# A change to a kernel

A Trainium2 kernel in raw Bass. Each change is traced through the code before it is run; then its result is given, and at the end why.

## The inputs

From the reference program:

~~~python
D_MODEL = 2048
BATCH = 1
SEQ = 256
DEPTH = 1
DEC_BATCH = 8
DEC_SEQ = 8
PAST_LEN = 1024
PAGE_SIZE = 128
HEAD_DIM = 64
RW_WIDTH = D_MODEL // 2
RW_HEADS = RW_WIDTH // HEAD_DIM
AT_WIDTH = D_MODEL - RW_WIDTH
AT_HEADS = AT_WIDTH // HEAD_DIM
MIX_WIDTH = RW_WIDTH + AT_WIDTH
DECAY_LORA = 64
ICLR_LORA = 64
GATE_LORA = 128
GN_EPS = 64e-5
IDX_HEADS = 16
IDX_DIM = 64
TOPK_MAX = 256
Q_BLOCK = 128
N_BUCKETS = 32
MAX_DISTANCE = 128
MEM_TOKENS = 256
X_HEADS = 4
X_HEAD_DIM = 128
X_WIDTH = X_HEADS * X_HEAD_DIM
N_GROUPS = 4
EXPERTS_PER_GROUP = 8
N_EXPERTS = N_GROUPS * EXPERTS_PER_GROUP
TOP_K_EXPERT = 2
D_EXPERT = 512
MOE_BLOCK = 64
NORM_EPS = 1e-6
RW_SPLITS = [RW_WIDTH, 2 * RW_WIDTH, 3 * RW_WIDTH, 3 * RW_WIDTH + DECAY_LORA, 3 * RW_WIDTH + DECAY_LORA + ICLR_LORA]
RW_PROJ = 3 * RW_WIDTH + DECAY_LORA + ICLR_LORA + GATE_LORA
AT_PROJ = 3 * AT_WIDTH + IDX_HEADS * IDX_DIM + IDX_DIM + IDX_HEADS
PROJ_WIDTH = RW_PROJ + AT_PROJ
~~~

The reference program's inputs, by name, type and shape:

~~~text
x_prompt: float32 [1, 256, 2048]
x_sample: float32 [8, 8, 2048]
mem_prompt: float32 [1, 256, 2048]
cache_k: float32 [1, 80, 128, 16, 64]
cache_v: float32 [1, 80, 128, 16, 64]
cache_idx_k: float32 [1, 80, 128, 64]
page_table: int32 [8, 8]
state_wkv: float32 [1, 8, 16, 64, 64]
state_shift: float32 [1, 8, 3328]
cache_mem_k: float32 [1, 8, 256, 4, 128]
cache_mem_v: float32 [1, 8, 256, 4, 128]
g_mix: float32 [1, 2048]
w_in: float32 [1, 2048, 7504]
mu_shift: float32 [1, 3328]
rw_w0: float32 [1, 1024]
rw_w2: float32 [1, 64, 1024]
rw_a0: float32 [1, 1024]
rw_a2: float32 [1, 64, 1024]
rw_g2: float32 [1, 128, 1024]
rw_kk: float32 [1, 1024]
rw_ka: float32 [1, 1024]
rw_rk: float32 [1, 16, 64]
rw_ln_g: float32 [1, 1024]
rw_ln_b: float32 [1, 1024]
w_out: float32 [1, 2048, 2048]
g_cross: float32 [1, 2048]
g_mem: float32 [1, 2048]
w_cq: float32 [1, 2048, 512]
w_ck: float32 [1, 2048, 512]
w_cv: float32 [1, 2048, 512]
w_co: float32 [1, 512, 2048]
g_ffn: float32 [1, 2048]
w_rg: float32 [1, 2048, 4]
b_rg: float32 [1, 4]
w_re: float32 [1, 2048, 32]
b_re: float32 [1, 32]
w_e1: float32 [1, 32, 2048, 512]
w_e3: float32 [1, 32, 2048, 512]
w_e2: float32 [1, 32, 512, 2048]
rel_bias: float32 [32, 16]
g_final: float32 [2048]
~~~

## The kernel

This version passes the check below. Parts that the changes do not touch are left out, as marked.

~~~python
import math
from contextlib import ExitStack
import numpy as np
import concourse.bass as bass
from concourse import mybir
F32 = mybir.dt.float32
I32 = mybir.dt.int32
ALU = mybir.AluOpType
ACT = mybir.ActivationFunctionType
AXX = mybir.AxisListType.X
P = 128
D = 2048
KT = D // P
SP_, SS = 256, 64
TOK = SP_ + SS
DB, T = 8, 8
TILES = [(0, 128), (128, 128), (256, 64)]
HD = 64
NH = 16
HP = NH // 2
RWT = 26
RWP = RWT * P
ATC = 4176
ATT = 33
# ... lines 25 to 31 stand in the diff
XW, XH, MEM = 512, 4, 256
NE, NG, EPG, DE = 32, 4, 8, 512
EPS = 1e-6
SLOTS = 64
RING = 6
GN_EPS = 64e-5
TOPK_P, TOPK_S = 64, 256
REV = 1536
PRM_ORDER = [("mu_shift", 26), ("g_mix", 16), ("rw_w0", 8), ("rw_a0", 8), ("rw_kk", 8), ("rw_ka", 8), ("rw_rk", 8),
             ("rw_ln_g", 8), ("rw_ln_b", 8), ("g_cross", 16), ("PAD", 14), ("g_ffn", 16), ("g_mem", 16)]
PRM = {}
_at = 0
for _n, _k in PRM_ORDER:
    PRM[_n] = (_at, _k)
    _at += _k
PRM_GROUPS = (P - PRM.pop("PAD")[1], _at - P)
def consts():
    p = np.arange(P)
    out = {}
    ident = np.eye(P, dtype=np.float32)
    bones = (p[:, None] // HD == p[None, :] // HD).astype(np.float32)
    def chunk_masks(m, c):
        s, t = np.arange(m)[:, None], np.arange(m)[None, :]
        same = s // c == t // c
        return np.stack([same & (s < t), same & (s <= t)], 1), same & (t < s)
    ab16, lo16 = chunk_masks(64, CP)
    ab8, lo8 = chunk_masks(64, CS)
# ... lines 59 to 69 stand in the diff
        where[n] = (at, a.shape[1])
        at += a.shape[1]
        parts.append(a)
    out["c_main"] = np.ascontiguousarray(np.concatenate(parts, 1))
    to_head = np.stack([2 * j + p[:, None] // HD == np.arange(NH)[None, :] for j in range(HP)], 1)
    out["c_heads"] = np.ascontiguousarray(np.concatenate([to_head.reshape(P, -1), pad(to_head.transpose(2, 1, 0))], 1).astype(np.float32))
    q = np.arange(2 * P)
    cn = np.where(np.arange(SP_)[None, :] <= q[:, None], 0, NEG).reshape(2, P, SP_).transpose(1, 0, 2)
    bq = np.arange(SS)
    cns = np.where((bq[:, None] // T == bq[None, :] // T) & (bq[None, :] % T <= bq[:, None] % T), 0, NEG)
    hq = np.arange(P)
    rep = np.stack([(bq[:, None] // T == b) & (bq[:, None] % T == hq[None, :] % T) for b in range(DB)], 1)
    reph = np.zeros((P, P))
    reph[64:80] = np.arange(NH)[:, None] == hq[None, :] // T
    dqq = hq[:, None] % T == bq[None, :] % T
    at, parts = 0, []
    for n, a in [("cn", cn), ("cns", pad(cns)), ("rep", pad(rep)), ("reph", reph), ("dqq", dqq), ("iota", p[:, None])]:
        a = a.reshape(P, -1).astype(np.float32)
        where[n] = (at, a.shape[1])
        at += a.shape[1]
        parts.append(a)
    out["c_dsa"] = np.ascontiguousarray(np.concatenate(parts, 1))
    at, parts = 0, []
    for n, a in [("ones", np.ones((P, P))), ("upto", p[:, None] <= p[None, :]), ("iota_slots", np.broadcast_to(np.arange(SLOTS), (P, SLOTS)))]:
        a = a.reshape(P, -1).astype(np.float32)
# ... lines 95 to 97 left out
    out["c_moe"] = np.ascontiguousarray(np.concatenate(parts, 1))
    dist = np.maximum(PAST + T - 1 - np.arange(REV), 0)
    far = 16 + (np.log(np.maximum(dist, 1).astype(np.float32) / np.float32(16)) / np.float32(np.log(8.0)) * np.float32(16)).astype(np.int32)
    bucket = np.where(dist < 16, dist, np.minimum(far, 31))
    out["c_bkt"] = (np.arange(32)[:, None] == bucket[None, :]).astype(np.float32)
# ... lines 103 to 108 left out
def view(flat, at, *dims, rows=P):
    letters = "abcdef"[:len(dims)]
    z = flat[0:rows, at:at + math.prod(dims)]
    return z.rearrange(f"p ({' '.join(letters)}) -> p {' '.join(letters)}", **dict(zip(letters[1:], dims[1:]))) if len(dims) > 1 else z
def build(nc, I, O, C):
    st = ExitStack()
    with st:
# ... lines 116 to 121 left out
        cw = lambda n: cm[:, CW[n][0]:CW[n][0] + CW[n][1]]
# ... lines 123 to 126 left out
        xf = x1[:, :, :].rearrange("p t d -> p (t d)")
# ... lines 128 to 133 left out
        with ExitStack() as work_scope:
            work = work_scope.enter_context(nc.sbuf_tensor("work", [P, 16384], F32))
            wf = work[:, :]
            A = {"xf": xf, "wf": wf, "x1": x1, "s_rv": sems.lasting("bias_rows_out"), "s_aop": sems.lasting("prompt_attention_out"),
# ... lines 138 to 140 left out
            with ExitStack() as tmp:
# ... lines 142 to 146 left out
                S.update(vtp=view(xf, 0, 2, AT), aop=view(xf, 2048, HP, SP_), ikw=view(xf, 5632, 3, 80), fa=view(wf, 0, ATT, TOK), ik2=view(wf, 10560, TOK),
                         iqs=view(wf, 10880, DB, HP, 2, T), wts=view(wf, 11904, 576), nm=view(wf, 12480, 2, SP_))
# ... lines 149 to 158 left out
            with ExitStack() as tmp:
                al = lambda n, s, d=F32: tmp.enter_context(nc.sbuf_tensor(n, s, d))
                R = {"t": [al(f"t{i}", [P, HP, TOK])[:, :, :] for i in range(1, 7)] + [al("ar", [P, 2, HP, TOK])], **A}
# ... lines 162 to 213 left out
def norm_to_features(ph, tag, x, sizes, gain, ht, wait_x, tb, scratch, out=None, by_row=False):
    nc, pool_dma_sem, sem, bank, cm, cw, pcol, prm, fr, retire = ph
# ... lines 216 to 228 left out
    def dve(v):
        v.memset(eps, EPS).then_inc(eps_set, 1)
        def scale(t):
# ... lines 232 to 235 left out
            src, dst = x[:m, t, :], out[:m, t, :]
            if by_row:
                src, dst = src.rearrange("m (p k) -> m k p", p=P), dst.rearrange("m (k p) -> m k p", p=P)
            v.tensor_scalar(dst, src, stats[:m, 3, t:t + 1], None, ALU.mult).then_inc(hrm, 1)
        scale(0)
        for t, m in enumerate(sizes):
            for q in range(KT // 4):
# ... lines 243 to 245 left out
                v.tensor_tensor(ht[:, 4 * q:4 * q + 4, 128 * t:128 * t + m],
                                bank[tb[q % 2]][:, 0:4 * m].rearrange("p (a m) -> p a m", a=4),
                                gain[:, 4 * q:4 * q + 4].unsqueeze(2).to_broadcast([P, 4, m]), ALU.mult).then_inc(tpr, 1)
# ... lines 249 to 261 left out
PCH = 256
IQ0, K0, V0, Q0 = 1, 9, 17, 25
FILL_SELECT, FILL_PROMPT, FILL_PROMPT0 = KT * (ATT - K0), 112, 16
class Projection:
    def __init__(self, sems, bank, w, ht, fa, fr, win):
# ... lines 267 to 272 left out
        self.dst = [fa[:80, 32, :]] + [fa[:, i, :] for i in at_tiles[1:]] + [fr[:, i, :] for i in range(RWT)]
        self.width = [80] + [P] * (self.n - 1)
        self.cols = [(RWP + 4096, 80)] + [(RWP + P * i, PCH) for i in at_tiles[1::2]] + [(P * i, PCH) for i in range(0, RWT, 2)]
# ... lines 276 to 278 left out
    def free_chunks(self, tiles):
        last = lambda c: max(n for n in range(self.n) if self.chunk[n] == c)
        return len([c for c in range(len(self.cols)) if c < 2 or last(c - 2) < tiles])
    def load(self, sp, upto):
        while self.sp_at < min(upto, len(self.cols)):
# ... lines 284 to 286 left out
            col, width = self.cols[c]
            sp.dma_start(self.w[:, c % 2, :, 0:width], self.win[:, :, col:col + width]).then_inc(self.s_w[c % 2], 16)
# ... lines 289 to 304 left out
    def take(self, a, upto):
        while self.act_at < min(upto, self.n):
            n = self.act_at
            a.wait_ge(self.made, n + 1)
            a.activation(self.dst[n], self.bank[self.bank_no[n]][:self.width[n], 0:TOK], ACT.Copy).then_inc(self.taken, 1)
            self.act_at += 1
def project(ph, I, C, pj, rev_d, tp_d, bs_d, S):
    nc, pool_dma_sem, sem, bank, cm, cw, pcol, prm, fr, retire = ph
    ht, ss, cd, pti, ki, ci = S["ht"], S["ss"], S["cd"], S["pti"], S["ki"], I["cache_idx_k"][0]
    frf = fr[:, :, :].rearrange("p n c -> p (n c)")
    x = view(S["wf"], 0, 3, D)
# ... lines 316 to 340 left out
    with nc.Block() as block:
        @block.sync
        def _(sp):
# ... lines 344 to 356 left out
            sp.dma_start(pti[:, :], I["page_table"].rearrange("b n -> (b n)").unsqueeze(0)).then_inc(s_pt, 16)
# ... lines 358 to 415 left out
MEMX, MEMW, MEMT = 3200, (7296, 0), 11392
def load_recurrent_constants(sp, I, C, S):
    wf, s_lora = S["wf"], S["s_lora"]
    sp.dma_start(view(wf, LORA["w2a2"], NH * HD, rows=64), I["rw_w2"][0]).then_inc(s_lora, 16)
    sp.dma_start(wf[64:P, LORA["w2a2"]:LORA["w2a2"] + NH * HD], I["rw_a2"][0]).then_inc(s_lora, 16)
    sp.dma_start(view(wf, LORA["heads"], CONSTS["c_heads"].shape[1]), C["c_heads"]).then_inc(s_lora, 16)
    sp.dma_start(view(wf, MEMX, 2, D), I["mem_prompt"][0].rearrange("(t p) d -> p t d", p=P)).then_inc(S["s_memx"], 16)
    sp.dma_start(view(wf, LORA["g2"], NH * HD), I["rw_g2"][0]).then_inc(s_lora, 16)
def load_memory_weights(sp, I, S, c):
    dst = view((S["wf"], S["xf"])[c % 2], MEMW[c % 2], KT, PCH)
    src = I[("w_ck", "w_cv")[c // 2]][0].rearrange("(kt p) n -> p kt n", p=P)[:, :, PCH * (c % 2):PCH * (c % 2) + PCH]
    sp.dma_start(dst, src).then_inc(S["s_wm"][c % 2], 16)
def rwkv_prepare(ph, I, O, C, mkv_d, R):
    nc, pool_dma_sem, sem, bank, cm, cw, pcol, prm, fr, retire = ph
# ... lines 430 to 435 left out
    w2a2, g2, heads = view(wf, LORA["w2a2"], NH * HD), view(wf, LORA["g2"], NH * HD), view(wf, LORA["heads"], CONSTS["c_heads"].shape[1])
    mx, mw, mt = view(wf, MEMX, 2, D), [view((wf, R["xf"])[i], MEMW[i], KT, PCH) for i in range(2)], view(wf, MEMT, KT, MEM)
    mkv = view(R["xf"], 4096, 2, 2, XW)
# ... lines 439 to 451 left out
    bc = lambda name, n=8: pcol(name)[:, 0:n].unsqueeze(2).to_broadcast([P, n, TOK])
    with nc.Block() as block:
# ... lines 454 to 466 left out
        def _(v):
# ... lines 468 to 481 left out
            d(v.tensor_scalar(t1, t1, -float(np.exp(-0.5)), None, ALU.mult))
# ... lines 483 to 487 left out
            for j in range(HP):
                ins = v.tensor_tensor_scan(t3[:, j, :], cw("scan"), t1[:, j, :], 0.0, ALU.mult, ALU.add)
# ... lines 490 to 500 left out
            for src, dst in ((t4, t1), (kk, t2)):
                for a, b, c in ((0, SP_, CP), (SP_, TOK, CS)):
                    n = (b - a) // c
                    cut = lambda z: z[:, :, a:b].rearrange("p h (n c) -> p h n c", c=c)
                    end = t6[:, :, a + c - 1:b:c].unsqueeze(3).to_broadcast([P, HP, n, c])
                    d(v.tensor_tensor(cut(dst), cut(src), end, ALU.mult))
        @block.scalar
        def _(a):
            a.activation(fr[0:64, 24, :], fr[0:64, 24, :], ACT.Tanh).then_inc(squashed, 1)
            a.activation(fr[:, 25, :], fr[:, 25, :], ACT.Sigmoid).then_inc(squashed, 1)
            def take(n, dst, func, bias=0.0):
                a.wait_ge(z_made, n + 1)
                a.activation(dst, bank[n % 4][:, 0:TOK], func, **({} if func == ACT.Copy else {"bias": bias})).then_inc(z_read, 1)
# ... lines 514 to 603 left out
                    lhs, rhs = {"decay": (w2a2[0:64, c], fr[0:64, 24, :]), "iclr": (w2a2[64:P, c], fr[64:P, 24, :]),
                                "bonus": (cw("bones"), t5[:, j, :]),
                                "gate": (g2[:, c], fr[:, 25, :])}[kind]
                    if n >= 4:
                        e.wait_ge(z_read, n - 3)
                    e.matmul(bank[n % 4][:, 0:TOK], lhs, rhs, start=True, stop=True).then_inc(z_made, 1)
                    n += 1
                    memory({"decay": 0, "iclr": 2, "bonus": 1, "gate": 1}[kind])
            memory(KT * 8 - at[0])
def rwkv_core(ph, I, O, ao_d, R):
    nc, pool_dma_sem, sem, bank, cm, cw, pcol, prm, fr, retire = ph
    t1, t2, t3, t4, t5, t6, ar = R["t"]
    yt = t3
    kk, vv = fr[:, 8:16, :], fr[:, 16:24, :]
    with ExitStack() as tmp:
        al = lambda n, s, d=F32: tmp.enter_context(nc.sbuf_tensor(n, s, d))
        sta = al("sta", [P, 4, HD])
        ends = al("ends", [P, HP, SP_ // CP + 8])
    wf, xf = R["wf"], R["xf"]
# ... lines 623 to 629 stand in the diff
    so = t6f[0:HD, 16 * HD:32 * HD].rearrange("p (s a x) -> p s a x", s=2, a=4)
    stb = t6f[:, 32 * HD:36 * HD].rearrange("p (a i) -> p a i", a=4)
    stt = t6f[:, 36 * HD:40 * HD].rearrange("p (a i) -> p a i", a=4)
    ends_ready = sem("ends_ready")
    tm_made, tm_read, ab_made, ab_read = sem("tm_made"), sem("tm_read"), sem("ab_made"), sem("ab_read")
    akv_made, x_begun, xm_made, x_added = sem("akv_made"), sem("x_begun"), sem("xm_made"), sem("x_added")
    sq_made, sq_read, bv_spread, w_spread = sem("sq_made"), sem("sq_read"), sem("bv_spread"), sem("w_spread")
    map_made, map_read, add_read, qy_read = sem("map_made"), sem("map_read"), sem("add_read"), sem("qy_read")
    qy_made, add_made = sem("qy_made"), sem("add_made")
    st_ready, ser_made, y_read, si_turned = sem("state_ready"), sem("step_made"), sem("y_read"), sem("si_turned")
    si_in = [sem("si_in0"), sem("si_in1")]
# ... lines 641 to 652 stand in the diff
    EXPORTS = [(hg, b) for hg in range(2) for b in list(range(DB)) + [None]]
    def quads():
        k = 0
        for gi, (hg, ti) in enumerate(GROUPS):
            t0, m = TILES[ti]
            for q in range(1 if ti == 2 else 2):
                yield k, 2 * gi + q, gi, hg, ti, t0, m, q, 4 * hg + 2 * q
                k += 1
    def taken(buf, f, ti, i):
        if ti == 2:
            return buf[:, f // 2 % 2, 2 * (f % 2) + i, :, :].unsqueeze(2)
        return buf[:, f // 2 % 2, 2 * (f % 2):2 * (f % 2) + 2, E * i:E * i + E, :]
    def counts():
        xs, sq = [0], [0]
        for k, f0, gi, hg, ti, t0, m, q, hp in quads():
            xs.append(xs[-1] + NIT[ti])
            sq.append(sq[-1] + 2 * NIT[ti] - 3)
        return xs, sq
    def places(ti, q, spot):
        return (2 * spot, 2 * spot + 1) if ti == 2 else (8 * q + spot,)
    def parts(gi, place):
        if gi == 0:
            return
        hg, ti = GROUPS[gi - 1]
# ... lines 677 to 684 left out
        elif odd and c % (CP // 16) == CP // 16 - 1:
            yield "step", gi - 1, c // (CP // 16)
# ... lines 687 to 689 left out
    with nc.Block() as block:
# ... lines 691 to 698 left out
                    sp.dma_start(si[:, n % 2, :, :], I["state_wkv"][0, b, 8 * hg:8 * hg + 8].rearrange("h i j -> i h j")).then_inc(si_in[n % 2], 16)
                    n += 1
            nq = len(list(quads()))
            sp.wait_ge(ab_made, 6 * nq)
            sp.dma_start(fr[:, 8:16, :], ao_d).then_inc(R["s_ao"], 16)
            sp.wait_ge(qy_made, nq)
            load_high_rows(sp, I, R, 0)
            retire(sp)
        @block.gpsimd
        def _(g):
            n = [0]
            def send(gi, places):
                for place in places:
                    for part, cg, c in parts(gi, place):
                        if part != "export":
                            continue
                        hg, b = EXPORTS[n[0]]
                        n[0] += 1
                        g.wait_ge(so_read, n[0])
# ... lines 718 to 727 stand in the diff
                            ins = g.tensor_tensor(dst[:, v_, :, :], tms[:, v_, col, :].unsqueeze(1).to_broadcast([P, 8, HD]), em, ALU.mult)
                            if v_ % 2:
# ... lines 730 to 739 stand in the diff
        def _(a):
            ns = 0
            n = [0]
            def chain(gi, place):
                for part, cg, c in parts(gi, place):
                    if part == "export":
                        a.wait_ge(so_turned, n[0] + 1)
                        if n[0] >= 2:
                            a.wait_ge(so_out[n[0] % 2], 16 * (n[0] // 2))
                        a.activation(so[:, n[0] % 2, :, :], bank[CHB][:HD, :].rearrange("i (a x) -> i a x", a=4), ACT.Copy).then_inc(so_read, 1)
                        n[0] += 1
            for k, f0, gi, hg, ti, t0, m, q, hp in quads():
                for p_ in range(2):
                    a.wait_ge(tm_made, 2 * k + p_ + 1)
                    if k:
                        a.wait_ge(qy_made, k)
                    a.activation(tm[:, p_, :, :], bank[p_][:, :].rearrange("t (c x) -> t c x", c=4), ACT.Copy).then_inc(tm_read, 1)
                a.wait_ge(tm_read, 2 * k + 2)
                if ti == 2:
                    a.activation(xx[:, :, 0:HD], tms[:, :, 0, :], ACT.Copy).then_inc(x_begun, 1)
                else:
                    a.activation(xx[:, :, 0:HD], tm[:, :, 0, :].rearrange("t a (p j) -> t a p j", p=2), ACT.Copy).then_inc(x_begun, 1)
                for place in places(ti, q, 0):
                    chain(gi, place)
                a.wait_ge(akv_made, k + 1)
                a.activation(xx[:, :, HD:P], bank[0][:, 0:4 * HD].rearrange("t (h j) -> t h j", h=4), ACT.Copy).then_inc(x_begun, 1)
                nit = NIT[ti]
                for it in range(nit - 1):
                    if it < 3:
                        for place in places(ti, q, it + 1):
                            chain(gi, place)
                    for half in range(2 if it < nit - 2 else 1):
                        a.wait_ge(sq_made, ns + 1)
                        a.activation(pw[:, it % 2, half, :, 0:SS], bank[SQB[it][half]][:, 0:4 * SS].rearrange("t (h s) -> t h s", h=4),
                                     ACT.Copy).then_inc(sq_read, 1)
                        ns += 1
                for spot in range(min(nit, 4), 6):
                    for place in places(ti, q, spot):
                        chain(gi, place)
                for f in range(f0, f0 + (2 if ti == 2 else 1)):
                    a.wait_ge(map_made, f + 1)
                    for i in range(2):
                        ins = a.activation(taken(mts, f, ti, i), bank[MAPB[i]][:, 0:(8 if ti == 2 else 2 * E) * HD].rearrange("p (a b j) -> p a b j", a=(8 if ti == 2 else 2), j=HD), ACT.Copy)
                    ins.then_inc(map_read, 1)
                for place in places(ti, q, 6) + places(ti, q, 7):
                    chain(gi, place)
            for place in range(16):
                chain(NGR, place)
        @block.vector
        def _(v):
            d = chain_of(v, cch)
            n = {"step": 0, "ready": 0, "load": 0, "export": 0}
            v.tensor_copy(ends[:, :, 0:SP_ // CP], t6[:, :, CP - 1:SP_:CP]).then_inc(ends_ready, 1)
            v.tensor_copy(ends[:, :, SP_ // CP:], t6[:, :, SP_ + CS - 1::CS]).then_inc(ends_ready, 1)
            v.wait_ge(ends_ready, 2)
            def chain(gi, place):
                for part, cg, c in parts(gi, place):
                    hg, ti = GROUPS[cg]
                    t0, _ = TILES[ti]
                    C = CP if ti < 2 else CS
# ... lines 800 to 803 left out
                    if part == "load" or (ti == 0 and c == 0):
                        if n["export"]:
                            v.wait_ge(so_turned, n["export"])
                        if part == "load":
                            n["load"] += 1
                            v.wait_ge(si_turned, n["load"])
                            v.tensor_copy(sta[:, :, :], bank[CHB][:, 4 * CP:4 * CP + 4 * HD].rearrange("p (a i) -> p a i", a=4)).then_inc(st_ready, 1)
# ... lines 811 to 816 left out
                    end = ends[:, 4 * hg:4 * hg + 4, t0 // CP + c].unsqueeze(2).to_broadcast([P, 4, HD])
# ... lines 818 to 821 left out
                    dst = sta if ti < 2 else stb
                    if ti == 2 and n["export"]:
                        v.wait_ge(so_turned, n["export"])
                    v.tensor_tensor(dst[:, :, :], stt[:, :, :], bank[CHB][:, 4 * CP:4 * CP + 4 * HD].rearrange("p (a i) -> p a i", a=4), ALU.add).then_inc(st_ready, 1)
# ... lines 826 to 830 left out
            for k, f0, gi, hg, ti, t0, m, q, hp in quads():
                two = cw("ab16" if ti < 2 else "ab8").rearrange("s (a t) -> s a t", a=2)
                low = cw("lo16" if ti < 2 else "lo8")
                for i in range(2 if ti == 2 else 0):
                    v.wait_ge(ab_made, 6 * k + 2 * i + 2)
                    v.tensor_tensor((ab, ak)[i][:, :, :, 0:m], bank[2 + 2 * i][:, :].rearrange("s (h a t) -> s h a t", h=4, a=2),
                                    two.unsqueeze(1).to_broadcast([P, 4, 2, m]), ALU.mult).then_inc(ab_read, 2)
                if ti == 2:
                    v.wait_ge(ab_made, 6 * k + 6)
                    v.tensor_tensor(a1[:, :, 0:m], bank[6][:, 0:4 * m].rearrange("s (h t) -> s h t", h=4),
                                    low.unsqueeze(1).to_broadcast([P, 4, m]), ALU.mult).then_inc(ab_read, 2)
                for i in range(4 if ti < 2 else 0):
                    v.wait_ge(ab_made, 6 * k + i + 1)
                    dst = (ab, ak)[i // 2]
                    v.tensor_tensor(dst[:, i % 2::2, :, 0:SS],
                                    bank[2 + i][:, 0:4 * SS].rearrange("s (h a t) -> s h a t", h=2, a=2),
                                    two.unsqueeze(1).to_broadcast([P, 2, 2, SS]), ALU.mult).then_inc(ab_read, 1)
                for i in range(2 if ti < 2 else 0):
                    v.wait_ge(ab_made, 6 * k + 5 + i)
                    v.tensor_tensor(a1[:, i::2, 0:SS], bank[(6, 1)[i]][:, 0:2 * SS].rearrange("s (h t) -> s h t", h=2),
                                    low.unsqueeze(1).to_broadcast([P, 2, SS]), ALU.mult).then_inc(ab_read, 1)
                for place in places(ti, q, 0):
                    chain(gi, place)
                v.wait_ge(x_begun, 2 * k + 2)
                nit = NIT[ti]
                for it in range(nit):
                    v.wait_ge(xm_made, x_at[k] + it + 1)
                    v.tensor_tensor(xx[:, :, :], xx[:, :, :], bank[it % 2][:, :].rearrange("t (h x) -> t h x", h=4), ALU.add).then_inc(x_added, 1)
                    if it < 4:
                        for place in places(ti, q, it + 1):
                            chain(gi, place)
                    v.wait_ge(x_added, x_at[k] + it + 1)
# ... lines 863 to 874 stand in the diff
                for f in range(f0, f0 + nf):
                    v.wait_ge(add_made, f + 1)
                    for i in range(2):
                        ins = v.tensor_copy(taken(nns, f, ti, i), bank[ADDB[i]][:, 0:(8 if ti == 2 else 2 * E) * HD].rearrange("p (a b j) -> p a b j", a=(8 if ti == 2 else 2), j=HD))
                    ins.then_inc(add_read, 1)
                for place in places(ti, q, 6):
                    chain(gi, place)
                v.wait_ge(qy_made, k + 1)
                if ti == 2:
                    v.tensor_tensor(qys[:, gi % 2, 0, :, 0:m], bank[QYB][:, 0:4 * m].rearrange("p (a t) -> p a t", a=4), ar[:, 1, hp:hp + 4, t0:t0 + m],
                                    ALU.add).then_inc(qy_read, 2)
                    v.tensor_copy(qys[:, gi % 2, 1, :, 0:m], bank[QYB][:, 4 * m:8 * m].rearrange("p (a t) -> p a t", a=4)).then_inc(qy_read, 2)
                for r in range(2 if ti < 2 else 0):
                    part, got = slice(SS * r, SS * r + SS), bank[QYH[r]][:, 0:4 * SS].rearrange("p (b a t) -> p b a t", b=2, a=2)
                    v.tensor_tensor(qys[:, gi % 2, 0, 2 * q:2 * q + 2, part], got[:, 0], ar[:, 1, hp:hp + 2, t0 + SS * r:t0 + SS * r + SS], ALU.add)
                    v.tensor_copy(qys[:, gi % 2, 1, 2 * q:2 * q + 2, part], got[:, 1]).then_inc(qy_read, 1)
                for place in places(ti, q, 7):
                    chain(gi, place)
                v.wait_ge(add_read, f0 + nf)
                v.wait_ge(qy_read, 2 * f0 + 2 * nf)
# ... lines 895 to 897 left out
        def _(e):
            n = {"step": 0, "ready": 0, "load": 0, "export": 0}
            half = lambda z, h: z[HD * (h % 2):HD * (h % 2) + HD]
            def chain(gi, place):
                for part, cg, c in parts(gi, place):
                    hg, ti = GROUPS[cg]
                    C = CP if ti < 2 else CS
# ... lines 905 to 916 left out
                    if part == "load":
                        nb = n["load"]
                        e.wait_ge(si_in[nb % 2], 16 * (nb // 2 + 1))
                        for p_ in range(4):
                            ins = e.transpose(bank[CHB][:, 4 * CP + p_ * HD:4 * CP + (p_ + 1) * HD],
# ... lines 922 to 925 left out
                    elif part == "step":
                        for p_ in range(4):
                            for h in (0, 1):
                                e.matmul(half(bank[CHB][:, 4 * CP + p_ * HD:4 * CP + (p_ + 1) * HD], h), half(mts[:, buf, p_, c, :], h),
                                         half(sta[:, p_, :], h), start=True, stop=True)
                        for p_ in range(4):
                            for h in (0, 1):
                                ins = e.matmul(half(bank[CHB][:, p_ * C:(p_ + 1) * C], h), half(sta[:, p_, :], h),
                                               half(qys[:, buf, 0, p_, C * c:C * (c + 1)], h), start=True, stop=True)
# ... lines 935 to 943 left out
            for k, f0, gi, hg, ti, t0, m, q, hp in quads():
                tok = slice(t0, t0 + m)
                cols = lambda h: slice(HD * (h % 2), HD * (h % 2) + HD)
                for b in range(2):
                    for i, src in enumerate((ar[:, 0], t1, t2, vv)):
                        if ti < 2:
                            ins = e.transpose(bank[b][:, i * P:(i + 1) * P], src[:, hp + b, tok], ident)
                        else:
                            for p_ in (2 * b, 2 * b + 1):
                                for r in (0, 1):
                                    c = HD * (4 * (p_ % 2) + i)
                                    ins = e.matmul(half(bank[b][:, c:c + HD], r), half(src[:, hp + p_, tok], r), half(ident, r)[:, HD * r:HD * r + HD],
                                                   start=True, stop=True)
                    ins.then_inc(tm_made, 1)
                if k:
                    e.wait_ge(map_read, f0)
                    e.wait_ge(add_read, f0)
                    e.wait_ge(qy_read, 2 * f0)
                for i, src in enumerate((t4, kk)):
                    for h in range(4):
                        if ti < 2:
                            for r in (0, 1):
                                ins = e.matmul(half(bank[2 + 2 * i + h % 2][:, (h // 2) * P:(h // 2 + 1) * P], r), half(src[:, hp + h // 2, tok], h)[:, SS * r:SS * r + SS],
                                               half(ar[:, :, hp + h // 2, tok], h)[:, :, SS * r:SS * r + SS], start=True, stop=True)
                            if h >= 2:
                                ins.then_inc(ab_made, 1)
                        else:
                            for r in (0, 1):
                                ins = e.matmul(half(bank[2 + 2 * i][:, 2 * m * h:2 * m * (h + 1)], r), half(src[:, hp + h, tok], r),
                                               half(ar[:, :, hp + h, tok], r), start=True, stop=True)
                    if ti == 2:
                        ins.then_inc(ab_made, 2)
                e.wait_ge(tm_read, 2 * k + 2)
                for h in range(4):
                    if ti < 2:
                        for r in (0, 1):
                            ins = e.matmul(half(bank[(6, 1)[h % 2]][:, (h // 2) * SS:(h // 2 + 1) * SS], r), half(ar[:, 0, hp + h // 2, tok], h)[:, SS * r:SS * r + SS],
                                           half(t4[:, hp + h // 2, tok], h)[:, SS * r:SS * r + SS], start=True, stop=True)
                        if h >= 2:
                            ins.then_inc(ab_made, 1)
                    else:
                        for r in (0, 1):
                            ins = e.matmul(half(bank[6][:, m * h:m * (h + 1)], r), half(ar[:, 0, hp + h, tok], r), half(t4[:, hp + h, tok], r),
# ... lines 987 to 991 left out
                def each(out, lhs, rhs):
                    e.matmul(half(out, 0), half(lhs, 0), half(rhs, 0), start=True, stop=True)
                    return e.matmul(half(out, 1), half(lhs, 1), half(rhs, 1), start=True, stop=True)
                vh = (lambda h: tm[:, h // 2, 3, cols(h)]) if ti < 2 else (lambda h: tms[:, h, 3, :])
# ... lines 996 to 1001 left out
                nit = NIT[ti]
                for it in range(nit):
                    if it:
                        e.wait_ge(x_added, x_at[k] + it)
                        e.wait_ge(sq_read, sq_at[k] + min(2 * it, 2 * nit - 3))
                    up = (lambda h: ab[:, h, 0, 0:SS]) if it == 0 else (lambda h: pw[:, (it - 1) % 2, 0, h, 0:SS])
                    lo = (lambda h: a1[:, h, 0:SS]) if it == 0 else (lambda h: pw[:, (it - 1) % 2, 1, h, 0:SS])
                    for h in range(4):
                        ins = each(bank[it % 2][:, h * P:(h + 1) * P], up(h), xx[:, h, :])
                    ins.then_inc(xm_made, 1)
                    if it < nit - 1:
                        for h in range(4):
                            ins = each(bank[SQB[it][0]][:, h * SS:(h + 1) * SS], lo(h), up(h))
                        ins.then_inc(sq_made, 1)
                    if it < nit - 2:
                        for h in range(4):
                            ins = each(bank[SQB[it][1]][:, h * SS:(h + 1) * SS], up(h), lo(h))
                        ins.then_inc(sq_made, 1)
                    if it < 4:
                        for place in places(ti, q, it + 1):
                            chain(gi, place)
                for spot in range(nit + 1, 5):
# ... lines 1024 to 1047 stand in the diff
                        for p_ in (2 * b, 2 * b + 1):
                            ins = each(bank[MAPB[p_ % 2]][:, :], xx[:, p_, 0:HD], bxs[:, p_, :, :])
                        ins.then_inc(map_made, 1)
                        if b:
                            e.wait_ge(add_read, f0 + 1)
# ... lines 1053 to 1059 stand in the diff
                                    ins = e.matmul(half(bank[ADDB[p_ % 2]][:, :], r), half(tms[:, p_, 1 + i, :], r),
                                                   half((wx, vxs)[i][:, p_, :, :], r), start=(i == 0), stop=(i == 1))
                        ins.then_inc(add_made, 1)
                for place in places(ti, q, 6):
                    chain(gi, place)
                e.wait_ge(map_read, f0 + (2 if ti == 2 else 1))
                for turn in ((0, 1), (2, 3)) if ti < 2 else ((0,), (1,), (2,), (3,)):
                    for i in range(3):
                        for h in turn:
                            lhs, rhs = ((xx[:, h, 0:HD], ab), (xx[:, h, HD:P], ab), (vh(h), ak))[i]
                            if ti < 2:
                                for r in (0, 1):
                                    out = half(bank[QYH[r]][:, (2 * (i > 0) + h // 2) * SS:(2 * (i > 0) + h // 2 + 1) * SS], h)
                                    ins = e.matmul(out, half(lhs, r), half(rhs[:, h, 1, 0:SS], r), start=(i < 2), stop=(i != 1))
                            else:
                                out = bank[QYB][:, (4 * (i > 0) + h) * m:(4 * (i > 0) + h + 1) * m]
                                for r in (0, 1):
                                    ins = e.matmul(half(out, r), half(lhs, r), half(rhs[:, h, 1, 0:m], r), start=(i < 2), stop=(i != 1))
                ins.then_inc(qy_made, 1)
# ... lines 1079 to 1088 left out
def load_high_rows(sp, I, R, c):
    src = I["w_out"][0].rearrange("(kt p) n -> p kt n", p=P)[:, KT // 2:, CH * c:CH * c + CH]
    sp.dma_start(view(R["wf"], 0, 2, KT, CH)[:, 1 - c, KT // 2:, :], src).then_inc(R["s_whigh"][c], 16)
def early_products(e, bank, fr, R, at, count):
    w = view(R["wf"], 0, 2, KT, CH)
# ... lines 1094 to 1109 left out
def rwkv_finish(ph, I, O, C, R):
    nc, pool_dma_sem, sem, bank, cm, cw, pcol, prm, fr, retire = ph
# ... lines 1112 to 1115 left out
    heads = view(t4.rearrange("p a b -> p (a b)"), 0, CONSTS["c_heads"].shape[1])
    w = view(R["wf"], 0, 2, KT, CH)
    hs = HeadSums(heads)
    nr = R["al"]("gnroot", [NH, TOK])
    bc = lambda name: pcol(name)[:, 0:8].unsqueeze(2).to_broadcast([P, 8, TOK])
# ... lines 1121 to 1185 left out
def dsa_select(ph, I, O, pj, rev_d, tp_d, bs_d, S):
    nc, pool_dma_sem, sem, bank, cm, cw, pcol, prm, fr, retire = ph
# ... lines 1188 to 1199 left out
    rl, acc, rln, wsc = view(S["xf"], 4096, 2, SP_), view(S["xf"], 4608, 2, SP_), view(S["xf"], 5120, DB, SS), view(S["xf"], 5872, 2, NH)
    sc, turns = view(S["wf"], 12992, KEYS, rows=SS), view(S["wf"], 14080, 2, KEYS)
# ... lines 1202 to 1212 left out
    cols = KEY_COLS[0:2]
    spread_q = lambda b: iqs[:, b, :, :, :].rearrange("p h a q -> p (h a q)")
    tail = K0 + 3 + 4
    with nc.Block() as block:
# ... lines 1217 to 1241 left out
        def _(g):
            for b in range(DB):
                if b >= 2:
                    g.wait_ge(kit_made, 2 * (b - 1))
                g.tensor_copy(kd[:, b % 2, :, :, :], ki[:, b, :, :].unsqueeze(2).to_broadcast([P, NPG, 2, HD])).then_inc(kd_done, 1)
# ... lines 1247 to 1308 left out
        def _(a):
# ... lines 1310 to 1329 left out
            for b in range(DB):
                for i, (c0, c1) in enumerate(cols):
# ... lines 1332 to 1339 left out
            for g, (t, t0, m, c, kind, o) in enumerate(groups):
                a.wait_ge(kt_made, g + 1)
                if kind == "k":
                    if t == 2 and o == 0:
                        a.wait_ge(s_kv[0], 48)
                    dst = ktok[:m, t % 2, o * P:o * P + 512]
                else:
                    dst = vtp[:, t, o * P:o * P + 512] if t < 2 else vts[:, o * P:o * P + 512]
                a.activation(dst, bank[g % 2][:m, :], ACT.Copy).then_inc(kt_read, 1)
# ... lines 1349 to 1351 left out
        def _(v):
# ... lines 1353 to 1378 left out
            for qt in range(2):
# ... lines 1380 to 1385 left out
                top_mask(v, d, scp, m8, turns[:, 0, 0:nk], turns[:, 1, 0:nk], cum[:, 0:nk], one[:, 0:1].to_broadcast([P, nk]), need, TOPK_P, nm[:, qt, 0:nk], P)
# ... lines 1387 to 1390 left out
            for i, (c0, c1) in enumerate(cols):
# ... lines 1392 to 1395 left out
            top_mask(v, d, sc[:, :], m8, turns[0:SS, 0, :], turns[0:SS, 1, :], cum[0:SS, :], one[0:SS, 0:1].to_broadcast([SS, KEYS]), need, TOPK_S, nms[:, :], SS)
# ... lines 1397 to 1416 left out
def dsa_prompt(ph, I, O, pj, tp_d, ao_d, S):
    nc, pool_dma_sem, sem, bank, cm, cw, pcol, prm, fr, retire = ph
# ... lines 1419 to 1422 left out
    bp, lg, pt = view(S["wf"], 12992, 2, 2, SP_), view(S["wf"], 14016, 2, 2, SP_), view(S["wf"], 15040, 2, 4, P)
    s_bp = [sem("bias_in0"), sem("bias_in1")]
    bm_done, qk_made, lg_done, mx_done, ex_done, rc_done = [sem("p_" + n) for n in ("bm", "qk", "logits", "max", "exp", "recip")]
    nrm, pt_made, pt_read, o_made, o_read, qkn_done = [sem("p_" + n) for n in ("norm", "turned", "taken", "o", "o_read", "sample_qk_kept")]
    units = [(qt, hp) for qt in range(2) for hp in range(HP)]
    fill = (FILL_PROMPT - FILL_PROMPT0) // len(units) // 2
    def normalize(g, n):
        nk = P * (units[n][0] + 1)
        g.wait_ge(rc_done, n + 1)
        g.tensor_tensor(lg[:, n % 2, :, 0:nk], lg[:, n % 2, :, 0:nk], sm[:, 2, n % 2, :].unsqueeze(2).to_broadcast([P, 2, nk]), ALU.mult).then_inc(nrm, 1)
# ... lines 1433 to 1439 left out
    with nc.Block() as block:
# ... lines 1441 to 1455 left out
        def _(g):
            for n, (qt, hp) in enumerate(units):
                nk = P * (qt + 1)
                g.wait_ge(s_bp[n % 2], 16 * (n // 2 + 1))
                g.tensor_tensor(bp[:, n % 2, :, 0:nk], bp[:, n % 2, :, 0:nk], nm[:, qt, 0:nk].unsqueeze(1).to_broadcast([P, 2, nk]), ALU.add).then_inc(bm_done, 1)
# ... lines 1461 to 1526 left out
def load_page(sp, I, pti, dst, src, i):
    page = sp.value_load(pti[0:1, i:i + 1], min_val=0, max_val=I["cache_k"].shape[1] - 1)
    return sp.dma_start(dst, src[bass.DynSlice(page, 1), :, :].squeeze(0))
KEY_COLS = [(0, 512), (512, 1024), (1024, KEYS)]
def sample_attention(ph, I, O, C, pj, bs_d, ao_d, S):
    nc, pool_dma_sem, sem, bank, cm, cw, pcol, prm, fr, retire = ph
# ... lines 1533 to 1540 left out
    vp, kp, ktr = view(S["xf"], 0, VPN, AT), view(wf, 0, NPG, AT), view(wf, 8192, HP, 512)
    pt, bs, lg, om = view(wf, 12288, 9, P), view(wf, 13440, KEYS), view(wf, 14528, KEYS), view(wf, 15616, 2 * P)
    sho, lgn = view(wf, 15872, 9, RWT), view(wf, 16128, SS)
# ... lines 1544 to 1552 left out
    cols = KEY_COLS[0:2]
# ... lines 1554 to 1567 left out
    with nc.Block() as block:
        @block.sync
        def _(sp):
# ... lines 1571 to 1591 left out
            dst = O["shift_s"][0].rearrange("b (c p) -> (b c) p", p=P)
            for g in range(2):
                sp.dma_start(dst[104 * g:104 * g + 104, :], shw[:, 1 + g, :]).then_inc(s_sho, 16)
# ... lines 1595 to 1728 left out
        def _(v):
# ... lines 1730 to 1739 left out
            def shift(g):
# ... lines 1741 to 1749 left out
                d(v.tensor_tensor(dd, dd, pcol("mu_shift")[:, c0:c0 + n].unsqueeze(2).to_broadcast([P, n, TOK]), ALU.mult))
# ... lines 1751 to 1757 left out
            for b in range(DB):
                if b:
                    v.wait_ge(pt_made, 3 * b)
                for i, (c0, c1) in enumerate(cols):
# ... lines 1762 to 1777 left out
def mix_out(ph, I, O, mkv_d, S):
    nc, pool_dma_sem, sem, bank, cm, cw, pcol, prm, fr, retire = ph
# ... lines 1780 to 1786 left out
    w = view(S["wf"], 0, 2, KT, CH)
# ... lines 1788 to 1794 left out
    with nc.Block() as block:
        @block.sync
        def _(sp):
            for i, dst in enumerate((mk, mv)):
                sp.dma_start(dst[:, :, :], mkv_d[i]).then_inc(s_mkv, 16)
# ... lines 1800 to 1807 left out
            sp.dma_start(view(S["wf"], 0, XH, D), I["w_co"][0].rearrange("(h p) n -> p h n", p=P)).then_inc(S["s_wco"], 16)
# ... lines 1809 to 1826 left out
        def _(v):
            v.memset(eps, EPS).then_inc(n_eps, 1)
            v.wait_ge(S["s_x1"], 48)
            def keep(t):
                m = TILES[t][1]
                for q in range(KT // 4):
                    v.wait_ge(n_turned, 4 * t + q + 1)
                    v.tensor_tensor(ht[:, 4 * q:4 * q + 4, P * t:P * t + m], bank[4 + q % 3][:, 0:4 * m].rearrange("p (a m) -> p a m", a=4),
                                    pcol("g_cross")[:, 4 * q:4 * q + 4].unsqueeze(2).to_broadcast([P, 4, m]), ALU.mult).then_inc(n_kept, 1)
# ... lines 1836 to 1904 left out
def cross(ph, I, O, S):
    nc, pool_dma_sem, sem, bank, cm, cw, pcol, prm, fr, retire = ph
    x1, mk, mv, mkt, qt_, ckk = S["x1"], S["mk"], S["mv"], S["mkt"], S["qt"], S["ckk"]
    cvv, wco = view(S["wf"], 8192, 4, 2, XW), view(S["wf"], 0, XH, D)
# ... lines 1909 to 1927 left out
    with nc.Block() as block:
# ... lines 1929 to 2057 left out
        def _(v):
# ... lines 2059 to 2062 left out
            def softmax(n):
# ... lines 2064 to 2078 left out
                v.tensor_tensor(lg[:, n, 0:w, :], lg[:, n, 0:w, :], sm[:, n, 2, 0:w].unsqueeze(2).to_broadcast([P, w, MEM]), ALU.mult).then_inc(nrm, 1)
# ... lines 2080 to 2093 left out
def route(ph, I, S):
    nc, pool_dma_sem, sem, bank, cm, cw, pcol, prm, fr, retire = ph
# ... lines 2096 to 2124 left out
    with nc.Block() as block:
# ... lines 2126 to 2165 left out
        def _(v):
# ... lines 2167 to 2175 left out
            b3 = lambda z, n: z.unsqueeze(2).to_broadcast([P, 3, n])
# ... lines 2177 to 2183 left out
            d(v.tensor_tensor(el.rearrange("p t (g x) -> p t g x", g=NG), el.rearrange("p t (g x) -> p t g x", g=NG),
                              eg[:, :, :].unsqueeze(3).to_broadcast([P, 3, NG, EPG]), ALU.add))
# ... lines 2186 to 2189 left out
            v.tensor_tensor(ex[:, :, :], el, m8[:, :, 0:1].to_broadcast([P, 3, NE]), ALU.subtract).then_inc(subs, 1)
# ... lines 2191 to 2210 left out
def load_expert_unit(sp, I, S, p, u, ahead=0):
    w, s_w = S["w"], S["s_w"]
    for a_ in range(2):
# ... lines 2214 to 2218 left out
        if u < 8:
# ... lines 2220 to 2222 left out
            dst = w[:, u % RING, a_, :].rearrange("p (k n) -> p k n", k=4)
        else:
# ... lines 2225 to 2227 left out
            dst = w[:, u % RING, a_, :]
        sp.dma_start(dst, src).then_inc(s_w[u % RING], 16)
def experts(ph, I, S):
    nc, pool_dma_sem, sem, bank, cm, cw, pcol, prm, fr, retire = ph
# ... lines 2232 to 2245 left out
    half = lambda z, a: z[SLOTS * a:SLOTS * a + SLOTS]
# ... lines 2247 to 2254 left out
    with nc.Block() as block:
# ... lines 2256 to 2285 left out
        def _(v):
            mine = lambda z, q: z[:, :, bass.DynSlice(4 * q, 4)].unsqueeze(3).to_broadcast([P, 3, 4, SLOTS])
            cut = lambda z: z.rearrange("p t (e s) -> p t e s", e=4)
            def onehots(r, q):
                v.tensor_tensor(cut(oh), cmw(cmo, "iota_slots").unsqueeze(1).unsqueeze(1).to_broadcast([P, 3, 4, SLOTS]), mine(slot, q), ALU.is_equal).then_inc(oh_ready, 1)
                v.wait_ge(oh_ready, r * QUADS + (q + 1))
            def take_rows(r, q, buf, h):
                for i in range(4):
                    v.wait_ge(xg_made, (r * QUADS + q) * 8 + (4 * h + i + 1))
                    k = first_k(h, i)
                    v.tensor_tensor(xg[buf][:, k:k + 3:2, :], bank[GB[i // 2][i % 2]][:, :].rearrange("p (k s) -> p k s", k=2),
                                    S["gx"][:, k:k + 3:2].unsqueeze(2).to_broadcast([P, 2, QS]), ALU.mult).then_inc(xg_read, 1)
# ... lines 2298 to 2351 left out
        def _(e):
            def gather(r, q, h):
                e.wait_ge(oh_ready, r * QUADS + (q + 1))
                for j in range(2):
                    for y in range(2):
# ... lines 2357 to 2360 left out
                        for i in range(2):
                            k = 8 * h + 4 * j + 2 * y + i
                            ins = e.matmul(bank[GB[j][i]][:, QS * y:QS * y + QS], half(hn[:, 2, k * P:(k + 1) * P], i), half(oh[:, 2, :], i),
# ... lines 2364 to 2370 left out
            def hidden(g, buf, h, units):
                for u in units:
                    e.wait_ge(s_w[u % RING], 64 * g + 32 * (u // RING + 1))
                    for k in range(4):
                        for a_ in range(2):
                            kk = 4 * (u % 4) + k
                            ins = e.matmul(half(bank[u // 4], a_), xg[buf][:, kk, P * h + SLOTS * a_:P * h + SLOTS * a_ + SLOTS],
                                           w[:, u % RING, a_, DE * k:DE * k + DE], start=(kk == 0), stop=(kk == KT - 1))
                    ins.then_inc(w_used, 1)
            def scatter(g):
                e.wait_ge(sg_read, g + 1)
                e.wait_ge(y_read, 4 * g + 4)
                for i, (t, t0, c) in enumerate(OUTS):
# ... lines 2384 to 2388 left out
                    else:
                        for a_ in range(2):
                            ins = e.matmul(half(b, a_), sg[:, t0:t0 + SS], ys[:, CH * (c + 2 * a_):CH * (c + 2 * a_) + CH], start=True, stop=True)
                    ins.then_inc(sc_made, 1)
            def step(r, q, buf, first, last):
                for h in range(2):
# ... lines 2395 to 2420 left out
                    for f in range(4):
                        u = 8 + f
                        e.wait_ge(s_w[u % RING], 64 * g + 32 * (u // RING + 1))
                        for c in range(4):
                            if f == 0 and c == 2 and not last:
                                e.wait_ge(xg_read, (r * QUADS + q) * 8 + (8 + 4 * h + 4))
                            for a_ in range(2):
                                ins = e.matmul(half(bank[2 + c], a_), ut[:, f, SLOTS * a_:SLOTS * a_ + SLOTS],
# ... lines 2429 to 2437 left out
    nc, pool_dma_sem, sem, bank, cm, cw, pcol, prm, fr, retire = ph
# ... lines 2439 to 2517 left out
~~~

## The check

Each version is built for the chip and then run in the instruction-level simulator with its race detector on. The run must end, and the outputs must be finite and agree with the reference within bounds. A version can fail by a data race, a semaphore race, a deadlock, NaN or inf, wrong values, a read of memory that it has not written, or a refusal by the build. The simulator fills memory that was never written with NaN and refuses most reads of bytes that still belong to an earlier tile.

## Change 1, to the kernel above

~~~diff
--- before.py
+++ after.py
@@ -25,7 +25,7 @@
 AT = NH * HD
 IDXW = NH ** -0.5 * HD ** -0.5
 CH = 512
-CP, CS = 32, 8
+CP, CS = 64, 8
 PAST, PAGE, NPG = 1024, 128, 8
 KEYS = PAST + SS
 NEG = -1.0e30
@@ -59,11 +59,10 @@
     scan = np.ones(TOK)
     scan[0:SP_:CP] = 0
     scan[SP_::CS] = 0
-    em2 = p[:, None] // CP % 2 == np.arange(2)[None, :]
     em8 = p[:, None] % SS // CS == np.arange(8)[None, :]
     pad = lambda a: np.concatenate([a.reshape(a.shape[0], -1), np.zeros((P - a.shape[0], a[0].size))], 0)
     cols = [("ident", ident), ("bones", bones), ("ab16", np.tile(ab16, (2, 1, 1))), ("lo16", np.tile(lo16, (2, 1))), ("ab8", np.tile(ab8, (2, 1, 1))), ("lo8", np.tile(lo8, (2, 1))),
-            ("scan", np.broadcast_to(scan, (P, TOK))), ("em2", em2), ("em8", em8)]
+            ("scan", np.broadcast_to(scan, (P, TOK))), ("em8", em8)]
     where, at, parts = {}, 0, []
     for n, a in cols:
         a = a.reshape(P, -1).astype(np.float32)
@@ -623,7 +622,7 @@
     mts, nns, qys = view(wf, 0, 2, 4, 8, HD), view(wf, 4096, 2, 4, 8, HD), view(wf, 8192, 2, 2, 4, P)
     tm, ab, ak, a1 = view(wf, 10240, 2, 4, P), view(wf, 11264, 4, 2, P), view(wf, 12288, 4, 2, P), view(wf, 13312, 4, P)
     pw, xx = view(wf, 13824, 2, 2, 4, P), view(wf, 15872, 4, P)
-    bx, vx, wx = view(xf, 0, 2, 8, P), view(xf, 2048, 2, 8, P), view(xf, 4096, 4, 8, HD)
+    wx = view(xf, 4096, 4, 8, HD)
     tms, bxs, vxs = view(wf, 10240, 4, 4, HD), view(xf, 0, 4, 8, HD), view(xf, 2048, 4, 8, HD)
     t6f = t6.rearrange("p a b -> p (a b)")
     si = t6f[0:HD, 0:16 * HD].rearrange("p (s h j) -> p s h j", s=2, h=8)
@@ -641,12 +640,12 @@
     so_turned, so_read = sem("so_turned"), sem("so_read")
     so_out = R["s_so"]
     cch = sem("core_dve_chain")
-    NIT = (5, 5, 3)
+    NIT = (6, 6, 3)
     E = HD // CP
     MAPB, ADDB = (2, 3), (4, 5)
     QYB, CHB = 6, 7
     QYH = (6, 2)
-    SQB = [(2, 3), (4, 5), (2, 3), (4, 5)]
+    SQB = [(2, 3), (4, 5), (2, 3), (4, 5), (2, 3)]
     ident = cw("ident")
     GROUPS = [(hg, ti) for hg in range(2) for ti in (2, 0, 1)]
     NGR = len(GROUPS)
@@ -718,10 +717,10 @@
                         dst = (O["wkv_p"][0, 0] if b is None else O["wkv_s"][0, b])[8 * hg:8 * hg + 8]
                         g.dma_start(dst.rearrange("h i j -> i h j"), so[:, (n[0] - 1) % 2, :, :].rearrange("i a (p j) -> i (a p) j", p=2)).then_inc(so_out[(n[0] - 1) % 2], 16)
             for k, f0, gi, hg, ti, t0, m, q, hp in quads():
-                g.wait_ge(tm_read, 2 * k + 2)
-                if k:
-                    g.wait_ge(add_made, f0)
                 if ti == 2:
+                    g.wait_ge(tm_read, 2 * k + 2)
+                    if k:
+                        g.wait_ge(add_made, f0)
                     em = cw("em8").unsqueeze(2).to_broadcast([P, 8, HD])
                     for dst, col in ((bxs, 1), (vxs, 3)):
                         for v_ in range(4):
@@ -730,10 +729,6 @@
                                 ins.then_inc(bv_spread, 1)
                     send(gi, range(16))
                     continue
-                em = cw("em2").unsqueeze(2).to_broadcast([P, E, P])
-                for dst, col in ((bx, 1), (vx, 3)):
-                    for p_ in range(2):
-                        g.tensor_tensor(dst[:, p_, 0:E, :], tm[:, p_, col, :].unsqueeze(1).to_broadcast([P, E, P]), em, ALU.mult).then_inc(bv_spread, 1)
                 send(gi, range(8 * q, 8 * q + 8))
             send(NGR, range(16))
         @block.scalar
@@ -863,12 +858,11 @@
                 for spot in range(nit + 1, 5):
                     for place in places(ti, q, spot):
                         chain(gi, place)
-                ne = E if ti < 2 else 8
-                em = cw("em2" if ti < 2 else "em8").unsqueeze(2).to_broadcast([P, ne, HD])
                 if k == 0:
                     v.wait_ge(R["s_mkv"], 96)
-                for h in range(4):
-                    v.tensor_tensor(wx[:, h, 0:ne, :], xx[:, h, HD:P].unsqueeze(1).to_broadcast([P, ne, HD]), em, ALU.mult).then_inc(w_spread, 1)
+                em = cw("em8").unsqueeze(2).to_broadcast([P, 8, HD])
+                for h in range(4 if ti == 2 else 0):
+                    v.tensor_tensor(wx[:, h, :, :], xx[:, h, HD:P].unsqueeze(1).to_broadcast([P, 8, HD]), em, ALU.mult).then_inc(w_spread, 1)
                 for place in places(ti, q, 5):
                     chain(gi, place)
                 nf = 2 if ti == 2 else 1
@@ -1024,24 +1018,23 @@
                     for place in places(ti, q, spot):
                         chain(gi, place)
                 e.wait_ge(x_added, x_at[k + 1])
-                e.wait_ge(bv_spread, 4 * k + 4)
                 if ti < 2:
                     for p_ in range(2):
                         for h in (2 * p_, 2 * p_ + 1):
                             for r in (0, 1):
                                 ins = e.matmul(half(bank[MAPB[r]][:, E * HD * p_:E * HD * (p_ + 1)], h), half(xx[:, h, 0:HD], r),
-                                               half(bx[:, p_, 0:E, cols(h)], r), start=True, stop=True)
+                                               half(tm[:, p_, 1, cols(h)], r), start=True, stop=True)
                     ins.then_inc(map_made, 1)
                     chain(gi, 8 * q + 5)
-                    e.wait_ge(w_spread, 4 * k + 4)
                     for p_ in range(2):
                         for i in range(2):
                             for h in (2 * p_, 2 * p_ + 1):
                                 for r in (0, 1):
                                     ins = e.matmul(half(bank[ADDB[r]][:, E * HD * p_:E * HD * (p_ + 1)], h), half(tm[:, p_, 1 + i, cols(h)], r),
-                                                   half((wx[:, h, 0:E, :], vx[:, p_, 0:E, cols(h)])[i], r), start=(i == 0), stop=(i == 1))
+                                                   half((xx[:, h, HD:P], tm[:, p_, 3, cols(h)])[i], r), start=(i == 0), stop=(i == 1))
                     ins.then_inc(add_made, 1)
                 else:
+                    e.wait_ge(bv_spread, 4 * (gi // 3 + 1))
                     for b in range(2):
                         if b:
                             e.wait_ge(map_read, f0 + 1)
@@ -1053,7 +1046,7 @@
                         else:
                             for place in places(ti, q, 5):
                                 chain(gi, place)
-                            e.wait_ge(w_spread, 4 * k + 4)
+                            e.wait_ge(w_spread, 4 * (gi // 3 + 1))
                         for p_ in (2 * b, 2 * b + 1):
                             for i in range(2):
                                 for r in (0, 1):
~~~

### Trace

1. Hunks, in order.
 - `CP` 32→64: masks `ab16`/`lo16`, `scan`, `ends`, columns of bank `CHB`, `E`.
 - `em2` removed from `c_main`.
 - Views `bx`, `vx` removed; `wx` stays at `xf` 4096.
 - `NIT` (5,5,3)→(6,6,3); `SQB` gains a fifth pair (2,3).
 - Pool: waits on `tm_read` and `add_made` only for `ti == 2`; spreads of `tm` removed.
 - Vector: `wx` and `w_spread` only for `ti == 2`.
 - TensorE: for `ti < 2`, operands come straight from `tm` and `xx`; `bv_spread` and `w_spread` waits use `4 * (gi // 3 + 1)`.

2. `CP` in shapes. `E = HD // CP` is 1. `ends` has 256//64 + 8 = 12 columns. The first copy takes `t6[:, :, 63:256:64]`, four columns into 0:4; the second takes eight into 4:12. The index `t0 // CP + c` gives 0..1 for tile 0, 2..3 for tile 1, and 4..11 for tile 2: inside. In `rwkv_prepare`, `a + c - 1:b:c` gives four ends for n = 4.

3. Bank `CHB`. Does `4 * CP:4 * CP + 4 * HD` still fit one bank? It is 256:512, exactly the 512 fp32 of a 2 KiB bank, and y occupies `p_ * C` up to 256. The two ranges are disjoint. Loads use the same 256:512 range in TensorE and Vector.

4. Chunk schedule. `odd and c % (CP // 16) == CP // 16 - 1` becomes c % 4 == 3, so c over eight values gives steps 0 and 1: two 64-token chunks of a 128-token tile. Step reads `mts[:, buf, p_, c, :]` for c = 0, 1 and `qys` columns 0:64, 64:128. The derivation of c from `place` is left out, as are the load and export conditions; the printed condition itself scales with `CP`. At `CP` 32 it fired at c = 1, 3, 5, 7, so 3 and 7 were already step positions.

5. Iterations. A strictly triangular 64-token matrix is nilpotent at power 64, and six doublings cover 2^6 = 64. Places: Scalar runs 0, then 1..3, then `range(min(nit, 4), 6)` = 4, 5, then 6, 7. Vector and TensorE run 1..4 under `it < 4`; `range(nit + 1, 5)` = range(7, 5) is empty, then 5, 6, 7. TensorE's opening place is not printed, but no changed value governs it. No place is lost or doubled.

6. Squares. `sq.append(... 2 * NIT[ti] - 3)` is 9. TensorE increments `sq_made` five times for half 0 (it 0..4) and four for half 1 (it 0..3): 9. Scalar runs `range(nit - 1)`, two halves for it < 4 and one at it = 4: 9. `SQB[4]` exists for both engines. The wait at it = 5 is min(10, 9) = 9.

7. Is bank 2 rewritten too early? At it = 2 TensorE waits for `sq_read` base+4, past it 0's two reads. At it = 4 it waits base+8, past it 2's. At it = 5 it waits base+9, so Scalar has emptied bank 2 before the map product writes `MAPB` (2,3). Banks 4, 5 were last read for it = 3, inside base+8, before `ADDB` is written.

8. `pw` slots. Scalar at it = 4 writes slot 0, last read by TensorE at it = 3. Its wait on the ninth `sq_made` follows those matmuls, and the Trainium skill's TensorE page states that MATMULs start and complete in program order. At it = 5 TensorE reads slot 0 half 0, which Scalar wrote before increment 9. Closed.

9. Product banks 0 and 1. At it = 5 bank 1 is written; its prior reader, the add at it = 3, is covered by `x_added` base+5. `e.wait_ge(x_added, x_at[k + 1])` stands for all six adds before the map, so the next quad's transposes into banks 0 and 1 follow the last read.

10. Map operands at `ti < 2`. lhs `half(xx[:, h, 0:HD], r)` is [64, 64]; rhs `half(tm[:, p_, 1, cols(h)], r)` is [64, 64]; out is 64 columns at 0 or 64, on partitions of half h. Both inputs start at partition 64r. Each bank takes one row half r, so different row tiles do not share a bank. `taken` gives [P, 2, 1, 64], and the source `0:128` split with a=2, j=64 has b=1: it matches.

11. Add operands. i = 0 pairs `tm` column 1 with `xx[:, h, HD:P]`; i = 1 pairs column 2 with `tm` column 3. Columns 1 and 3 are what `bx`, `vx` copied, masked by `em2`. With one chunk per 64-row half, there is no other chunk to mask out within half r, so the unmasked form is right. For p_ = 0, (h, r) picks distinct quadrants and banks; start then accumulate finishes before p_ = 1 starts in the same zero region. No open sum loses its bits.

12. Removed waits on TensorE. `bv_spread` had implied `tm` was ready; `e.wait_ge(tm_read, 2 * k + 2)` earlier in the quad gives that directly. `w_spread` had implied final `xx`; `x_added` at `x_at[k + 1]` gives that. Can Scalar overwrite `tm` or `xx` while they are read? Its next-quad copies wait `qy_made` k, issued after the map and add products on TensorE; `xx` follows in the same stream. Closed.

13. Removed Pool waits. For prompt quads Pool now only runs `send`, whose DMA follows `g.wait_ge(so_read, n[0])`; so no read of `tm` remains unguarded. At k = 5 (gi = 3, f0 = 6), Pool waits `tm_read` 12 and `add_made` 6, the latter being 2 + 2 + 2 from the three earlier groups. Old `bxs` and `vxs` reads are therefore done.

14. Counts. Pool increments `bv_spread` on odd `v_`, twice per destination, four per sample group: 4 at gi 0, 8 at gi 3. Vector's four `wx` writes match `w_spread` 4 and 8. The `s_mkv` wait at k = 0 remains before the first `wx` write, since k = 0 is a sample quad. The old `wx` readers precede the `qy_made` values Vector has already awaited.

15. Late loads. `load_high_rows` writes `wf` 12288:16384 after `qy_made` nq. `xx` at 15872 and `pw` at 13824 are last read by TensorE before that count, so the new direct reads are covered.

16. Numbers. The log decay per step is at least -exp(-0.5) ≈ -0.607 if the factor before it is a sigmoid, as its name and form suggest; over 64 steps -38.8, so the inverse reaches about 7e16. fp32 holds that, and masked products multiply finite values by 0. Kept terms have exponents that cancel; rounding of a sum near 39 costs about 4e-6 relative. Could higher powers amplify? For ordinary drawn keys they stay modest, though the bounds are not printed.

17. Weighing. No fault was found on the printed lines. The riskiest new access is TensorE reading `xx[:, h, HD:P]` directly, closed by `e.wait_ge(x_added, x_at[k + 1])` before it and Scalar's `qy_made` wait after it. What remains uncertain is the left-out chain branches and the accuracy of longer chunks. The version is forecast to pass.

Verdict before the run: it passes the check (chance of passing: 86 in 100).

### Result

The version deadlocked.

~~~text
DeadlockException: Deadlock detected!
simulate(): machine quiescent with 10 timeline(s) still parked — deadlock:
  Core 0: PE waits for ACT, ACT waits for PE.
  The program has branches, so an instruction said to be still to come may never run.
  Core 0: PE is stuck at I-10066 (EventSemaphore, just before kernel.py:915): so_read (Sem136) is 1 and must be >= 2. ACT I-8711 (Activation, kernel.py:744) would add 1, but comes 1 instruction after I-8709, where ACT is stuck; 16 more instructions would add to it.
  Core 0: ACT is stuck at I-8709 (Activation, kernel.py:768): sq_made (Sem250) is 11 and must be >= 12. PE I-10088 (Matmult, kernel.py:988) would add 1, but comes 21 instructions after I-10066, where PE is stuck; 66 more instructions would add to it.
  Core 0: SP is stuck at I-8551 (DMACopy, kernel.py:698): si_turned (Sem140) is 2 and must be >= 3. PE I-10070 (Matmult, kernel.py:915) would add 1, but comes 4 instructions after I-10066, where PE is stuck; 13 more instructions would add to it.
  Core 0: PL is stuck at I-8615 (DMACopy, kernel.py:718): so_read (Sem136) is 1 and must be >= 2. ACT I-8711 (Activation, kernel.py:744) would add 1, but comes 1 instruction aft
~~~

## Trying a fix

PE needs `so_read` 2, ACT needs `sq_made` 12. Quad 0 gives 3 `sq_made`, and quad 1 gives 8 by `it` 3, hence 11. PE then runs place 4 under `if it < 4`. The `si_turned` increment four instructions on marks its third load, likely queued behind the second export, which ACT must copy out of `bank[CHB]`. ACT runs places 1 to 3 in its loop and place 4 only after it. With `NIT` 5 its loop ended at `it` 3. `NIT` 6 adds `it` 4, whose square PE issues after place 4. SP's and PL's lines follow from this; PL's is cut. A repair can put ACT's place 4 before its wait for the `it` 4 square and run it once. Moving it at `it` 3 restores PE's and Vector's order and also serves place 12 of `q` 1.

~~~diff
--- before.py
+++ after.py
@@ -761,5 +761,5 @@
                 nit = NIT[ti]
                 for it in range(nit - 1):
-                    if it < 3:
+                    if it < 4:
                         for place in places(ti, q, it + 1):
                             chain(gi, place)
@@ -769,5 +769,5 @@
                                      ACT.Copy).then_inc(sq_read, 1)
                         ns += 1
-                for spot in range(min(nit, 4), 6):
+                for spot in range(min(nit, 5), 6):
                     for place in places(ti, q, spot):
                         chain(gi, place)
~~~

ACT now takes place 4 at `it` 3. PE has by then only needed `sq_read` base+6, which ACT has given, so PE turns the export, ACT copies it, and both go on to `it` 4. Prompt quads run spots 1 to 4 and then 5; sample quads with `NIT` 3 keep 1, 2 and then 3, 4, 5. No count changes. What remains is a hidden fault in left-out branches or the accuracy of 64-token chunks. Chance of passing: 85 in 100.

The patched version passed the check.

The pass confirms that giving Scalar place 4 at `it` 3 removes the deadlock, and that 64-token chunks meet the check's bounds; the patched version was not run on a chip. The patch cures the fault and keeps the change whole. Scalar's copies of the `it` = 3 squares now come behind place 4's export, if it has one. The second export's place rests on left-out lines, and the pass does not print it.

## Why change 1 failed

The rule is that two engines which wait for each other must run their shared work in compatible orders. Scalar has to copy an export before it waits for any squares that TensorE issues after TensorE's own wait for that copy.

Before the change, `NIT` 5 ended Scalar's loop at `it` = 3, whose squares TensorE issues before place 4, so running place 4 after the loop was harmless.

A chip (not run) would likely hang too: the Trainium skill's overview says that engines have their own instruction streams and synchronize only through semaphores.

The trace in hindsight. Step 5 went wrong. It listed the places per engine and ended "No place is lost or doubled", which is true. It treated equal sets of places as enough, and did not set each place against the `sq_made` waits around it. Step 6 had the counts right, with nine produced and nine consumed, but did not ask whether the ninth could be produced before Scalar reached place 4.

Two printed conditions side by side would have raised the suspicion: TensorE's `if it < 4:` and Scalar's `if it < 3:`, the latter in a loop over `range(nit - 1)` that now reaches `it` = 4. Scalar's export copy increments `so_read`; TensorE's own wait for that count is not printed, but it had to be reckoned with, since both use `bank[CHB]`.

The constant 4 in `min(nit, 4)` was quoted but never checked against the loop's new last trip. It was one more than the last place that the loop can give, and had to rise together with `if it < 3:`, as it does in the patched version.

To carry over. When a change lengthens a loop that several engines share and that has other work interleaved at fixed trips, write each engine's order of places and waits side by side; matching totals do not show that the orders agree.
